# A change to a kernel

A Trainium2 kernel in Tile. Each change is traced through the code before it is run; then its result is given, and at the end why.

## The inputs

From the reference program:

~~~python
D_MODEL = 1024
BATCH = 1
SEQ = 512
DEPTH = 2
EPS = 1e-6
D_FF = 2816
Q_BLOCK = 128
NUM_BUCKETS = 32
MAX_DISTANCE = 1024
ROPE_THETA = 10000.0
NEG_BIG = -1e30
DIFF_HEADS = 4
DIFF_QK_DIM = 32
DIFF_V_DIM = 64
DIL_HEADS = 6
DIL_HEAD_DIM = 64
DIL_PATTERNS = ((128, 1), (512, 4), (2048, 16))
MLA_HEADS = 6
MLA_Q_RANK = 256
MLA_KV_RANK = 128
MLA_NOPE_DIM = 64
MLA_ROPE_DIM = 32
MLA_V_DIM = 64
DIFF_WIDTH = DIFF_HEADS * DIFF_V_DIM
DIL_WIDTH = DIL_HEADS * DIL_HEAD_DIM
MLA_WIDTH = MLA_HEADS * MLA_V_DIM
MIX_WIDTH = DIFF_WIDTH + DIL_WIDTH + MLA_WIDTH
BIAS_HEADS = DIFF_HEADS + DIL_HEADS
IN_SIZES = (DIFF_HEADS * 2 * DIFF_QK_DIM, DIFF_HEADS * 2 * DIFF_QK_DIM, DIFF_WIDTH,
            DIL_WIDTH, DIL_WIDTH, DIL_WIDTH,
            MLA_Q_RANK, MLA_KV_RANK + MLA_ROPE_DIM)
IN_WIDTH = sum(IN_SIZES)
kernel_name = 'hybrid_parallel_diff_dilated_mla_encoder'
_drawn_inputs = setup_inputs
def setup_inputs(seed: int = 0) -> dict:
    key = jax.random.key(seed)
    keys = iter(jax.random.split(key, 32))
    L = DEPTH
    def w(shape, fan_in):
        return jax.random.normal(next(keys), shape, jnp.float32) * fan_in ** -0.5
    def g(shape):
        return 1.0 + 0.05 * jax.random.normal(next(keys), shape, jnp.float32)
    return {
        'x': jax.random.normal(next(keys), (BATCH, SEQ, D_MODEL), jnp.float32),
        'rel_bias': 0.5 * jax.random.normal(next(keys), (NUM_BUCKETS, BIAS_HEADS), jnp.float32),
        'ffn1_norm': g((L, D_MODEL)),
        'ffn1_wg': w((L, D_MODEL, D_FF), D_MODEL),
        'ffn1_wu': w((L, D_MODEL, D_FF), D_MODEL),
        'ffn1_wd': w((L, D_FF, D_MODEL), D_FF),
        'mix_norm': g((L, D_MODEL)),
        'w_in': w((L, D_MODEL, IN_WIDTH), D_MODEL),
        'diff_q_norm': g((L, DIFF_QK_DIM)),
        'diff_k_norm': g((L, DIFF_QK_DIM)),
        'diff_lambda': 0.1 * jax.random.normal(next(keys), (L, 4, DIFF_QK_DIM), jnp.float32),
        'diff_subln': g((L, DIFF_V_DIM)),
        'dil_q_norm': g((L, DIL_HEAD_DIM)),
        'dil_k_norm': g((L, DIL_HEAD_DIM)),
        'mla_q_norm': g((L, MLA_Q_RANK)),
        'mla_q_up': w((L, MLA_Q_RANK, MLA_HEADS * (MLA_NOPE_DIM + MLA_ROPE_DIM)), MLA_Q_RANK),
        'mla_kv_norm': g((L, MLA_KV_RANK)),
        'mla_kv_up': w((L, MLA_KV_RANK, MLA_HEADS * (MLA_NOPE_DIM + MLA_V_DIM)), MLA_KV_RANK),
        'mla_qn': g((L, MLA_NOPE_DIM + MLA_ROPE_DIM)),
        'mla_kn': g((L, MLA_NOPE_DIM + MLA_ROPE_DIM)),
        'w_o': w((L, MIX_WIDTH, D_MODEL), MIX_WIDTH),
        'ffn2_norm': g((L, D_MODEL)),
        'ffn2_wg': w((L, D_MODEL, D_FF), D_MODEL),
        'ffn2_wu': w((L, D_MODEL, D_FF), D_MODEL),
        'ffn2_wd': w((L, D_FF, D_MODEL), D_FF),
    }
def setup_inputs(seed=0):
    import zlib
    import numpy as np
    out = dict(_drawn_inputs(seed))
    spreads = {}
    factors = {'diff_q_norm': 2.886,
     'dil_q_norm': 8.0,
     'dil_k_norm': 8.0,
     'mla_q_norm': 8.0,
     'mla_kv_norm': 7.051,
     'mla_qn': 8.0,
     'mla_kn': 8.0}
    for name, (base, spread) in spreads.items():
        noise = np.random.default_rng([zlib.crc32(name.encode()), seed]).standard_normal(out[name].shape)
        drawn = base * np.exp(spread * noise) if base else spread * noise
        out[name] = __import__('jax').numpy.asarray(drawn.astype(out[name].dtype))
    for name, factor in factors.items():
        out[name] = (out[name] * factor).astype(out[name].dtype)
    return out
~~~

## The kernel

This version passes the check below. Parts that the changes do not touch are left out, as marked.

~~~python
import math
from contextlib import ExitStack
import numpy as np
import concourse.bass as bass
import concourse.tile as tile
from concourse import mybir
from concourse.masks import make_identity
from concourse._compat import with_exitstack
F32 = mybir.dt.float32
F32R = mybir.dt.float32r
AF = mybir.ActivationFunctionType
ALU = mybir.AluOpType
AX = mybir.AxisListType
PSUM = bass.MemoryType.PSUM
DRAM = bass.MemoryType.DRAM
P = 128
D = 1024
S = 512
L = 2
FF = 2816
KD = D // P
NT = S // P
EPS = 1e-6
BIG = 3.0e38
DIFF_H, DIL_H, MLA_H = 4, 6, 6
HEADS = DIFF_H + DIL_H
C_DQ, C_DV, C_LQ, C_LV, C_MQ = 0, 512, 768, 1536, 1920
LAG_T, LAG_AV, PREP = 2, 3, 1
FF_GROUPS = (2, 4, 4, 4, 4, 4)
@with_exitstack
def encoder_kernel(ctx: ExitStack, tc, T: dict, out):
    nc = tc.nc
    cp = ctx.enter_context(tc.tile_pool(name="cp", bufs=1))
    sb = ctx.enter_context(tc.tile_pool(name="sb", bufs=1))
    ps = ctx.enter_context(tc.tile_pool(name="ps", bufs=2, space=PSUM))
    dr = ctx.enter_context(tc.tile_pool(name="dr", bufs=1, space=DRAM))
    uid = [0]
    def nm(s):
        uid[0] += 1
        return f"{s}_{uid[0]}"
    def bank(tag):
        return ps.tile([P, 512], F32, tag=tag, bufs=PS_BUFS[tag], name=nm("ps" + tag))
    def t2k(tag, bufs, dt=F32, shape=(P, 512)):
        return sb.tile(list(shape), dt, tag=tag, bufs=bufs, name=nm(tag))
    def small(tag, shape, bufs=3):
        return sb.tile(list(shape), F32, tag=tag, bufs=bufs, name=nm(tag))
    PS_BUFS = {"A": 2, "B": 2, "C": 1, "D": 2, "E": 1}
    N_XG, N_A, N_PT, N_RAW, N_W, N_QK = 16, 6, 2, 2, 4, 8
    def split(hi, lo, src, scale=None):
        if scale is None:
            nc.scalar.activation(hi, src, AF.Copy)
            nc.vector.tensor_tensor(out=lo, in0=src, in1=hi.bitcast(F32), op=ALU.subtract)
        else:
            nc.scalar.activation(hi, src, AF.Copy, scale=scale)
            nc.vector.scalar_tensor_tensor(
                out=lo, in0=src, scalar=scale, in1=hi.bitcast(F32), op0=ALU.mult, op1=ALU.subtract
            )
    def mm3(o, a, b):
        n = len(a)
        for i in range(n):
            (ah, al), (bh, bl) = a[i], b[i]
            nc.tensor.matmul(o, ah, bh, start=(i == 0), stop=False)
            nc.tensor.matmul(o, ah, bl, start=False, stop=False)
            nc.tensor.matmul(o, al, bh, start=False, stop=(i == n - 1))
    ident = cp.tile([P, P], F32, name="ident")
    make_identity(nc, ident)
    ones = cp.tile([P, P], F32, name="ones")
    nc.vector.memset(ones, 1.0)
    nhalf = cp.tile([P, 64], F32, name="nhalf")
    nc.gpsimd.memset(nhalf, -0.5)
    def rstd(dst, ssq, n, cols):
        nc.vector.tensor_scalar(dst, ssq, 1.0 / n, EPS, op0=ALU.mult, op1=ALU.add)
        nc.gpsimd.tensor_tensor(out=dst, in0=dst, in1=nhalf[:, :cols], op=ALU.pow)
    xtok = []
    for t in range(NT):
        xt_ = sb.tile([P, D], F32, tag="whi", bufs=N_W, name=nm("xtok"))
        nc.sync.dma_start(xt_, T["x"][0, t * P:(t + 1) * P, :])
        xtok.append(xt_)
    grow = sb.tile([P, P], F32, tag="zn", bufs=3, name="grow")
    nc.vector.memset(grow, 1.0)
    G_COL = {}
    r0 = 0
    for name in ("ffn1_norm", "mix_norm", "ffn2_norm", "mla_q_norm", "mla_kv_norm"):
        n = T[name].shape[1] // P
        nc.scalar.dma_start(grow[r0:r0 + L * n, :], T[name].rearrange("l (k p) -> (l k) p", p=P))
        G_COL[name] = (r0, n)
        r0 += L * n
    for name, rep, w in (("diff_q_norm", 3, 32), ("diff_k_norm", 3, 32), ("dil_q_norm", 2, 64),
                         ("dil_k_norm", 2, 64), ("mla_qn", 1, 64), ("mla_kn", 1, 64)):
        for j in range(rep):
            nc.scalar.dma_start(grow[r0:r0 + L, j * w:(j + 1) * w], T[name][:, 0:w])
        G_COL[name] = (r0, 1)
        r0 += L
    gT = cp.tile([P, P], F32, name="gT")
    pg = bank("D")
    nc.tensor.transpose(pg[:, :P], grow, ident)
    nc.vector.tensor_copy(gT, pg[:, :P])
    def gcol(name, l, k=0):
        a, n = G_COL[name]
        c = a + l * n + k
        return gT[:, c:c + 1]
    for name, sc in (("diff_q_norm", 32 ** -0.5), ("dil_q_norm", 64 ** -0.5), ("mla_qn", 96 ** -0.5)):
        a, _ = G_COL[name]
        nc.vector.tensor_scalar(gT[:, a:a + L], gT[:, a:a + L], sc, None, op0=ALU.mult)
    xT = [cp.tile([P, S], F32, name=f"xT{k}") for k in range(KD)]
    for k in range(KD):
        px = bank("ABCD"[k % 4])
        for t in range(NT):
            nc.tensor.transpose(px[:, t * P:(t + 1) * P], xtok[t][:, k * P:(k + 1) * P], ident)
        nc.vector.tensor_copy(xT[k], px)
    def norm_operand(name, l):
        xg, sq = [], None
        for k in range(KD):
            h = t2k("xg", N_XG, F32R)
            lo = t2k("xg", N_XG, F32R)
            split(h, lo, xT[k], gcol(name, l, k))
            xg.append((h, lo))
            s_ = t2k("qk", N_QK)
            nc.scalar.activation(s_, xT[k], AF.Square)
            if k == 0:
                sq = t2k("o", 3)
                nc.gpsimd.tensor_copy(sq, s_)
            else:
                nc.gpsimd.tensor_tensor(out=sq, in0=sq, in1=s_, op=ALU.add)
        pst = bank("C")
        for t in range(NT):
            nc.tensor.matmul(pst[:, t:t + 1], sq[:, t * P:(t + 1) * P], ones[:, 0:1], start=True, stop=True)
        r = small("r", [P, NT], 2)
        rstd(r, pst[:, 0:NT], D, NT)
        return xg, r
    def row_bcast(r):
        dg = t2k("qk", N_QK)
        for t in range(NT):
            nc.vector.tensor_scalar(dg[:, t * P:(t + 1) * P], ident, r[:, t:t + 1], None, op0=ALU.mult)
        pb = bank("E")
        nc.tensor.matmul(pb, ones, dg, start=True, stop=True)
        rb = t2k("o", 3)
        nc.vector.tensor_copy(rb, pb)
        return rb
    def wload(src, shape):
        raw = sb.tile(list(shape), F32, tag="raw", bufs=N_RAW, name=nm("raw"))
        nc.sync.dma_start(raw, src)
        return raw
    def wsplit(src, shape):
        h = sb.tile(list(shape), F32R, tag="whi", bufs=N_W, name=nm("whi"))
        lo = sb.tile(list(shape), F32R, tag="wlo", bufs=N_W, name=nm("wlo"))
        split(h, lo, src)
        return h, lo
    def ffn(l, pre, last):
        xg, r = norm_operand(pre + "_norm", l)
        rb = row_bcast(r)
        wg = T[pre + "_wg"][l].rearrange("(k p) c -> p k c", p=P)
        wu = T[pre + "_wu"][l].rearrange("(k p) c -> p k c", p=P)
        wd = T[pre + "_wd"][l].rearrange("(j p) c -> p j c", p=P)
        def gate_up(m, raws, aT):
            i = m % 2
            c = slice(i * P, (i + 1) * P)
            rg, ru = raws
            gh, gl = wsplit(rg[:, :, c], [P, KD, P])
            pG = bank("A")
            mm3(pG, [(gh[:, k, :], gl[:, k, :]) for k in range(KD)], xg)
            uh, ul = wsplit(ru[:, :, c], [P, KD, P])
            pU = bank("B")
            mm3(pU, [(uh[:, k, :], ul[:, k, :]) for k in range(KD)], xg)
            tg = t2k("qk", N_QK)
            nc.vector.tensor_tensor(out=tg, in0=pG, in1=rb, op=ALU.mult)
            sg = t2k("qk", N_QK)
            nc.scalar.activation(sg, tg, AF.Silu)
            tu = t2k("qk", N_QK)
            nc.vector.tensor_tensor(out=tu, in0=pU, in1=rb, op=ALU.mult)
            nc.vector.tensor_tensor(out=tu, in0=tu, in1=sg, op=ALU.mult)
            ah = t2k("a", N_A, F32R)
            al = t2k("a", N_A, F32R) if len(aT) < 2 else t2k("pt", N_PT, F32R)
            split(ah, al, tu)
            aT.append((ah, al))
        def down(m0, gn, aT, final):
            for dp in range(KD // 2):
                rw = wload(wd[:, m0:m0 + gn, 2 * dp * P:2 * (dp + 1) * P], [P, gn, 2 * P])
                for i in range(2):
                    d = 2 * dp + i
                    dh, dl = wsplit(rw[:, :, i * P:(i + 1) * P], [P, gn, P])
                    pY = bank("D")
                    mm3(pY, [(dh[:, j, :], dl[:, j, :]) for j in range(gn)], aT)
                    nc.vector.scalar_tensor_tensor(
                        out=xT[d], in0=pY, scalar=0.5, in1=xT[d], op0=ALU.mult, op1=ALU.add
                    )
                    if final and last:
                        store_out(d)
        m0, pending = 0, None
        for gn in FF_GROUPS:
            aT = []
            for m in range(m0, m0 + gn):
                if m % 2 == 0:
                    cols = slice(m * P, (m + 2) * P)
                    raws = (wload(wg[:, :, cols], [P, KD, 2 * P]), wload(wu[:, :, cols], [P, KD, 2 * P]))
                gate_up(m, raws, aT)
                if m % 2 == 1 and pending is not None:
                    down(*pending, False)
                    pending = None
            pending = (m0, gn, aT)
            m0 += gn
        down(*pending, True)
    def store_out(d):
        po = bank("ABCE"[d % 4])
        for t in range(NT):
            nc.tensor.transpose(po[:, t * P:(t + 1) * P], xT[d][:, t * P:(t + 1) * P], ident)
        o = t2k("qk", N_QK)
        nc.vector.tensor_copy(o, po)
        nc.scalar.dma_start(
            out[0, :, d * P:(d + 1) * P].rearrange("(t p) c -> p t c", p=P),
            o.rearrange("p (t c) -> p t c", t=NT),
        )
    drep, ropeC, ropeS = [], {}, {}
    nlam = cp.tile([P, L], F32, name="nlam")
    subg = cp.tile([P, L, 64], F32, name="subg")
    def setup():
        rb33 = cp.tile([33, HEADS], F32, name="rb33")
        nc.vector.memset(rb33, 0.0)
        nc.vector.memset(rb33[32:33, DIFF_H:HEADS], 1.0)
        nc.scalar.dma_start(rb33[0:32, :], T["rel_bias"])
        oh = sb.tile([33, 1024], F32, tag="zl", bufs=1, name="oh")
        nc.scalar.dma_start(oh, T["c_onehot"])
        vec = sb.tile([HEADS, 1024], F32, tag="zq", bufs=1, name="vec")
        for j in range(2):
            pv = bank("C")
            nc.tensor.matmul(pv[:HEADS, :], rb33, oh[:, j * 512:(j + 1) * 512], start=True, stop=True)
            nc.vector.tensor_copy(vec[:, j * 512:(j + 1) * 512], pv[:HEADS, :])
        dvec = dr.tile([HEADS, 1024], F32, name="dvec")
        nc.scalar.dma_start(dvec, vec)
        drep.extend(dr.tile([P, 1024], F32, name=f"drep{h}") for h in range(HEADS))
        for h in range(HEADS):
            nc.scalar.dma_start(drep[h], dvec[h:h + 1, :].to_broadcast([P, 1024]))
        lamb = sb.tile([P, L, 4, 32], F32, tag="zn", bufs=3, name="lamb")
        nc.scalar.dma_start(lamb, T["diff_lambda"][None, :, :, :].to_broadcast([P, L, 4, 32]))
        lpr = sb.tile([P, L, 2, 32], F32, tag="zn", bufs=3, name="lpr")
        nc.vector.tensor_tensor(out=lpr, in0=lamb[:, :, 0::2, :], in1=lamb[:, :, 1::2, :], op=ALU.mult)
        ldot = cp.tile([P, L, 2], F32, name="ldot")
        nc.vector.tensor_reduce(out=ldot, in_=lpr, axis=AX.X, op=ALU.add)
        lexp = cp.tile([P, L, 2], F32, name="lexp")
        nc.scalar.activation(lexp, ldot, AF.Exp)
        nc.vector.tensor_tensor(out=nlam, in0=lexp[:, :, 1], in1=lexp[:, :, 0], op=ALU.subtract)
        nc.scalar.dma_start(subg, T["diff_subln"][None, :, :].to_broadcast([P, L, 64]))
        for l in range(L):
            li = 0.8 - 0.6 * math.exp(-0.3 * (l + 1))
            nc.vector.tensor_scalar(nlam[:, l:l + 1], nlam[:, l:l + 1], -li, None, op0=ALU.add)
            nc.vector.tensor_scalar(subg[:, l, :], subg[:, l, :], 1.0 - li, None, op0=ALU.mult)
        cs = sb.tile([P, NT, 2, 16], F32, tag="zn", bufs=3, name="cs")
        nc.scalar.dma_start(cs, T["c_rope"].rearrange("(t p) a c -> p t a c", p=P))
        for nme in ("mla_qn", "mla_kn"):
            gr = sb.tile([P, L, 32], F32, tag="zn", bufs=3, name=nm("gr"))
            nc.scalar.dma_start(gr, T[nme][None, :, 64:96].to_broadcast([P, L, 32]))
            for l in range(L):
                c_ = cp.tile([P, NT, 2, 16], F32, name=nm("rc"))
                s_ = cp.tile([P, NT, 2, 16], F32, name=nm("rs"))
                for a in range(2):
                    g_ = gr[:, l, None, a * 16:(a + 1) * 16].to_broadcast([P, NT, 16])
                    nc.vector.tensor_tensor(out=c_[:, :, a, :], in0=cs[:, :, 0, :], in1=g_, op=ALU.mult)
                    g_ = gr[:, l, None, (1 - a) * 16:(2 - a) * 16].to_broadcast([P, NT, 16])
                    nc.vector.tensor_tensor(out=s_[:, :, a, :], in0=cs[:, :, 1, :], in1=g_, op=ALU.mult)
                nc.vector.tensor_scalar(s_[:, :, 0, :], s_[:, :, 0, :], -1.0, None, op0=ALU.mult)
                ropeC[nme, l], ropeS[nme, l] = c_, s_
    def toeplitz(h):
        b = sb.tile([P, 896], F32, tag="toe", bufs=2, name=nm("toe"))
        nc.scalar.dma_start(b, bass.AP(drep[h].tensor, drep[h].offset + 127, [[1023, P], [1, 896]]))
        return b
    def mixer(l):
        xg, r = norm_operand("mix_norm", l)
        win = T["w_in"][l].rearrange("(k p) c -> p k c", p=P)
        def project(c0, n, dst):
            wl_ = []
            def load():
                raw = wload(win[:, :, c0:c0 + n], [P, KD, n])
                for hh in range(2):
                    h, lo = wsplit(raw[:, hh * 4:(hh + 1) * 4, :], [P, 4, n])
                    wl_.extend((h[:, k, :], lo[:, k, :]) for k in range(4))
            def piece(t):
                if t == 0:
                    load()
                pp = bank("A")
                tk = slice(t * P, (t + 1) * P)
                mm3(pp[:, :n], [(a[:, tk], b[:, tk]) for a, b in xg], wl_)
                nc.scalar.activation(dst(t), pp[:, :n], AF.Copy, scale=r[:, t:t + 1])
            return [lambda t=t: piece(t) for t in range(NT)]
        def group_ssq(z, a0, ng, w, rs):
            def piece(t):
                s_ = sb.tile([P, ng, w], F32, tag="zsq", bufs=1, name=nm("zsq"))
                nc.scalar.activation(s_.rearrange("p g d -> p (g d)"), z[:, t, a0 * w:(a0 + ng) * w], AF.Square)
                nc.vector.tensor_reduce(out=rs[:, t, :], in_=s_, axis=AX.X, op=ALU.add)
            return [lambda t=t: piece(t) for t in range(NT)]
        def flat_rstd(rs, w):
            rf = rs.rearrange("p t g -> p (t g)")
            rstd(rf, rf, w, rf.shape[-1])
        def transpose4(zsel, rows, tag="C"):
            pt = bank(tag)
            for t in range(NT):
                nc.tensor.transpose(pt[:rows, t * P:(t + 1) * P], zsel(t), ident)
            return pt
        mixT = []
        def close_pair(o):
            pt = transpose4(lambda t: o[:, t, :], P)
            h = t2k("xg", N_XG, F32R)
            lo = t2k("xg", N_XG, F32R)
            split(h, lo, pt)
            mixT.append((h, lo))
        def norm_heads(z, g, w, rsg, rep):
            zn = sb.tile([P, NT, rep, w], F32, tag="zn", bufs=3, name=nm("zn"))
            for rp in range(rep):
                nc.gpsimd.tensor_tensor(
                    out=zn[:, :, rp, :], in0=z[:, :, g * w:(g + 1) * w],
                    in1=rsg.to_broadcast([P, NT, w]), op=ALU.mult,
                )
            return zn
# ... lines 313 to 316 left out
        zd = sb.tile([P, NT, 512], F32, tag="zd", bufs=1, name=nm("zd"))
# ... lines 318 to 324 left out
        vd = sb.tile([P, NT, 256], F32, tag="v1", bufs=1, name=nm("vd"))
# ... lines 326 to 328 left out
        def pair_of(key, h):
            if h % 2 == 0:
                o_cur[key] = sb.tile([P, NT, P], F32, tag="o", bufs=3, name=nm("o"))
            return o_cur[key]
        def diff_head(h):
# ... lines 334 to 336 left out
            qk = {}
            def prep(c, j):
                g = 2 * h + c
                gname = ("diff_q_norm", "diff_k_norm")[j]
# ... lines 341 to 353 left out
            def score(c, t, pS):
                nc.tensor.matmul(pS, qk[c, 0][:96, t * P:(t + 1) * P], qk[c, 1][:96, :], start=True, stop=True)
            hd.score = score
            hd.v = lambda kt: vd[:, kt, h * 64:(h + 1) * 64]
            def done(av, inv):
                o = pair_of("d", h)
                w = small("dw", [P, NT, 64], 1)
                nc.vector.tensor_tensor(out=w, in0=av, in1=inv, op=ALU.mult)
                w2 = small("dw2", [P, NT, 64], 1)
                nc.scalar.activation(w2, w, AF.Square)
                rr = small("drr", [P, NT], 2)
                nc.vector.tensor_reduce(out=rr, in_=w2, axis=AX.X, op=ALU.add)
                rstd(rr, rr, 64, NT)
                nc.vector.tensor_tensor(out=w, in0=w, in1=rr[:, :, None].to_broadcast([P, NT, 64]), op=ALU.mult)
                nc.vector.tensor_tensor(
                    out=o[:, :, (h % 2) * 64:(h % 2) * 64 + 64], in0=w,
                    in1=subg[:, l, None, :].to_broadcast([P, NT, 64]), op=ALU.mult,
                )
                if h % 2 == 1:
                    late.append(lambda: close_pair(o))
            hd.done = done
            return hd
        zl = sb.tile([P, NT, 768], F32, tag="zl", bufs=1, name=nm("zl"))
        vl = sb.tile([P, NT, 384], F32, tag="v2", bufs=1, name=nm("vl"))
        rsl = [small("rsl", [P, NT, 6], 2) for _ in range(2)]
        fill = []
        for j in range(3):
            fill += project(C_LQ + 256 * j, 256, lambda t, j=j: zl[:, t, 256 * j:256 * (j + 1)])
            if j:
                fill += group_ssq(zl, 6 * (j - 1), 6, 64, rsl[j - 1])
                fill.append(lambda j=j: flat_rstd(rsl[j - 1], 64))
        for j in range(2):
            fill += project(C_LV + 192 * j, 192, lambda t, j=j: vl[:, t, 192 * j:192 * (j + 1)])
        def scaled_out(key, h):
            def done(av, inv):
                o = pair_of(key, h)
                nc.vector.tensor_tensor(out=o[:, :, (h % 2) * 64:(h % 2) * 64 + 64], in0=av, in1=inv, op=ALU.mult)
                if h % 2 == 1:
                    late.append(lambda: close_pair(o))
            return done
        def dil_head(h):
            hd = Head()
            hd.bias = DIFF_H + h
            qk = {}
            def prep(j):
                zn = norm_heads(zl, j * 6 + h, 64, rsl[j][:, :, h:h + 1], 2)
                pt = transpose4(lambda t: zn[:, t].rearrange("p a b -> p (a b)"), P, "CA"[j])
                gc = gcol(("dil_q_norm", "dil_k_norm")[j], l)
                hi = t2k("qk", N_QK, F32R)
                if j == 0:
# ... lines 404 to 408 left out
                    qk[0] = hi
                else:
                    lo = t2k("qk", N_QK, F32R)
                    split(hi, lo, pt, gc)
                    qk[1], qk[2] = hi, lo
            hd.prep = [lambda j=j: prep(j) for j in range(2)]
            def score(c, t, pS):
                q = qk[0][:, t * P:(t + 1) * P]
                nc.tensor.matmul(pS, q, qk[1], start=True, stop=False)
                nc.tensor.matmul(pS, q, qk[2], start=False, stop=True)
            hd.score = score
            hd.v = lambda kt: vl[:, kt, h * 64:(h + 1) * 64]
            hd.done = scaled_out("l", h)
            return hd
        zm = sb.tile([P, NT, 416], F32, tag="zm", bufs=1, name=nm("zm"))
        for j in range(2):
            fill += project(C_MQ + 208 * j, 208, lambda t, j=j: zm[:, t, 208 * j:208 * (j + 1)])
        st = small("mst", [P, 3, NT], 1)
        rqc = small("rqc", [P, 2, NT], 1)
        lat = []
        def lat_stats():
            for t in range(NT):
                for i, (a, b) in enumerate(((0, 256), (256, 384), (384, 416))):
                    s_ = sb.tile([P, 256], F32, tag="zsq", bufs=1, name=nm("zsq"))
                    nc.scalar.activation(s_[:, :b - a], zm[:, t, a:b], AF.Square, accum_out=st[:, i, t:t + 1])
            for i, n in enumerate((256, 128)):
                nc.vector.tensor_scalar(rqc[:, i, :], st[:, i, :], 1.0 / n, EPS, op0=ALU.mult, op1=ALU.add)
            rqcf = rqc.rearrange("p a t -> p (a t)")
            nc.gpsimd.tensor_tensor(out=rqcf, in0=rqcf, in1=nhalf[:, :2 * NT], op=ALU.pow)
        def lat_operand(j):
            pt = transpose4(lambda t: zm[:, t, j * P:(j + 1) * P], P)
            hi = t2k("xg", N_XG, F32R)
            lo = t2k("xg", N_XG, F32R)
            split(hi, lo, pt, gcol("mla_q_norm", l, j) if j < 2 else gcol("mla_kv_norm", l))
            lat.append((hi, lo))
        fill.append(lat_stats)
        fill += [lambda j=j: lat_operand(j) for j in range(3)]
        zq = sb.tile([P, NT, MLA_H, 96], F32, tag="zq", bufs=1, name=nm("zq"))
        vm = sb.tile([P, NT, 384], F32, tag="v1", bufs=1, name=nm("vm"))
        zk = sb.tile([P, NT, MLA_H, 64], F32, tag="zd", bufs=1, name=nm("zk"))
        rq = [small("rsq", [P, NT, 3], 2) for _ in range(2)]
        rk = small("rsk", [P, NT, MLA_H], 1)
        def q_up():
            raw = wload(T["mla_q_up"][l].rearrange("(k p) c -> p k c", p=P), [P, 2, 576])
            for j in range(2):
                h_, l_ = wsplit(raw[:, :, 288 * j:288 * (j + 1)], [P, 2, 288])
                for t in range(NT):
                    tk = slice(t * P, (t + 1) * P)
                    pp = bank("A")
                    mm3(pp[:, :288], [(lat[k][0][:, tk], lat[k][1][:, tk]) for k in range(2)],
                        [(h_[:, k, :], l_[:, k, :]) for k in range(2)])
                    nc.scalar.activation(
                        zq[:, t, 3 * j:3 * j + 3, :].rearrange("p a b -> p (a b)"), pp[:, :288], AF.Copy,
                        scale=rqc[:, 0, t:t + 1],
                    )
        def kv_up():
            raw = wload(T["mla_kv_up"][l], [P, 768])
            for j in range(2):
                h_, l_ = wsplit(raw[:, 384 * j:384 * (j + 1)], [P, 384])
                for t in range(NT):
                    tk = slice(t * P, (t + 1) * P)
                    pp = bank("A")
                    mm3(pp[:, :384], [(lat[2][0][:, tk], lat[2][1][:, tk])], [(h_, l_)])
                    p3 = pp[:, :384].rearrange("p (h c) -> p h c", h=3)
                    nc.scalar.activation(
                        zk[:, t, 3 * j:3 * j + 3, :], p3[:, :, 0:64], AF.Copy, scale=rqc[:, 1, t:t + 1]
                    )
                    nc.vector.tensor_scalar(
                        vm[:, t, 192 * j:192 * (j + 1)].rearrange("p (h c) -> p h c", h=3), p3[:, :, 64:128],
                        rqc[:, 1, t:t + 1], None, op0=ALU.mult,
                    )
        def k_ssq():
            for t in range(NT):
                s_ = sb.tile([P, MLA_H, 64], F32, tag="zsq", bufs=1, name=nm("zsq"))
                nc.scalar.activation(s_, zk[:, t], AF.Square)
                nc.vector.tensor_reduce(out=rk[:, t, :], in_=s_, axis=AX.X, op=ALU.add)
            nc.vector.tensor_tensor(
                out=rk, in0=rk, in1=st[:, 2, :][:, :, None].to_broadcast([P, NT, MLA_H]), op=ALU.add
            )
            flat_rstd(rk, 96)
        kr = small("kr", [P, NT, 32], 1)
        kr2 = small("kr2", [P, NT, 32], 1)
        def rotary():
            c_, s_ = ropeC["mla_kn", l], ropeS["mla_kn", l]
            for a in range(2):
                nc.vector.tensor_tensor(
# ... lines 495 to 500 left out
            nc.vector.tensor_tensor(out=kr, in0=kr, in1=kr2, op=ALU.add)
            c_, s_ = ropeC["mla_qn", l], ropeS["mla_qn", l]
            rot = sb.tile([P, NT, MLA_H, 32], F32, tag="toe", bufs=2, name=nm("rot"))
            for a in range(2):
                nc.vector.tensor_tensor(
                    out=rot[:, :, :, 16 * a:16 * a + 16], in0=zq[:, :, :, 80 - 16 * a:96 - 16 * a],
                    in1=s_[:, :, None, a, :].to_broadcast([P, NT, MLA_H, 16]), op=ALU.mult,
                )
            for a in range(2):
                qs = zq[:, :, :, 64 + 16 * a:80 + 16 * a]
                nc.vector.tensor_tensor(
                    out=qs, in0=qs, in1=c_[:, :, None, a, :].to_broadcast([P, NT, MLA_H, 16]), op=ALU.mult
                )
            nc.vector.tensor_tensor(out=zq[:, :, :, 64:96], in0=zq[:, :, :, 64:96], in1=rot, op=ALU.add)
        fill += [q_up, kv_up]
        for j in range(2):
            fill += group_ssq(zq.rearrange("p t h c -> p t (h c)"), 3 * j, 3, 96, rq[j])
            fill.append(lambda j=j: flat_rstd(rq[j], 96))
        fill += [k_ssq, rotary]
        def mla_head(h):
            hd = Head()
            qk = {}
            def prep(j):
                zn = sb.tile([P, NT, 96], F32, tag="zn", bufs=3, name=nm("zn"))
                if j == 0:
                    nc.gpsimd.tensor_tensor(
                        out=zn, in0=zq[:, :, h, :], in1=rq[h // 3][:, :, h % 3:h % 3 + 1].to_broadcast([P, NT, 96]),
                        op=ALU.mult,
                    )
                else:
                    nc.gpsimd.tensor_tensor(
                        out=zn[:, :, 0:64], in0=zk[:, :, h, :],
                        in1=rk[:, :, h:h + 1].to_broadcast([P, NT, 64]), op=ALU.mult,
                    )
                    nc.gpsimd.tensor_tensor(
                        out=zn[:, :, 64:96], in0=kr, in1=rk[:, :, h:h + 1].to_broadcast([P, NT, 32]), op=ALU.mult
                    )
                pt = transpose4(lambda t: zn[:, t, :], 96, "CA"[j])
                hi = t2k("qk", N_QK, F32R)
                lo = t2k("qk", N_QK, F32R)
                split(hi[:96], lo[:96], pt[:96], gcol(("mla_qn", "mla_kn")[j], l)[:96])
                qk[j] = (hi, lo)
            hd.prep = [lambda j=j: prep(j) for j in range(2)]
            def score(c, t, pS):
                tk = slice(t * P, (t + 1) * P)
                mm3(pS, [(qk[0][0][:96, tk], qk[0][1][:96, tk])], [(qk[1][0][:96, :], qk[1][1][:96, :])])
            hd.score = score
            hd.v = lambda kt: vm[:, kt, h * 64:(h + 1) * 64]
            hd.done = scaled_out("m", h)
            return hd
        late = []
        heads = [diff_head(h) for h in range(DIFF_H)] + [dil_head(h) for h in range(DIL_H)]
        heads += [mla_head(h) for h in range(MLA_H)]
        units = [(hd, t) for hd in heads for t in range(NT)]
        exps, pts = {}, {}
        def stage_score(u):
            hd, t = u
            if t == 0:
                hd.sums = [small(f"sum{c}", [P, NT], 4) for c in range(hd.maps)]
                if hd.bias is not None:
                    hd.toe = toeplitz(hd.bias)
            es = []
            for c in range(hd.maps):
                pS = bank("B")
                hd.score(c, t, pS)
                mx = small("mx", [P, 1], 8)
                e = t2k("a", N_A)
                acc = hd.sums[c][:, t:t + 1]
                if hd.toe is not None:
                    nc.vector.tensor_tensor_reduce(
                        out=e, in0=pS, in1=hd.toe[:, 384 - P * t:896 - P * t], op0=ALU.add, op1=ALU.min,
                        scale=-1.0, scalar=BIG, accum_out=mx,
                    )
                    nc.scalar.activation(e, e, AF.Exp, bias=mx, scale=-1.0, accum_out=acc)
                else:
                    nc.vector.tensor_reduce(out=mx, in_=pS, axis=AX.X, op=ALU.max, negate=True)
                    nc.scalar.activation(e, pS, AF.Exp, bias=mx, accum_out=acc)
                es.append(e)
            if hd.maps == 2:
                rec = small("rec", [P, 1], 8)
                nc.vector.reciprocal(rec, hd.sums[1][:, t:t + 1])
                nc.vector.tensor_tensor(out=rec, in0=rec, in1=hd.sums[0][:, t:t + 1], op=ALU.mult)
                nc.vector.tensor_tensor(out=rec, in0=rec, in1=nlam[:, l:l + 1], op=ALU.mult)
                nc.vector.scalar_tensor_tensor(
                    out=es[0], in0=es[1], scalar=rec, in1=es[0], op0=ALU.mult, op1=ALU.add
                )
            exps[id(hd), t] = es[0]
        def stage_transpose(u):
            hd, t = u
            e = exps.pop((id(hd), t))
            pT = bank("D")
            for kt in range(NT):
                nc.tensor.transpose(pT[:, kt * P:(kt + 1) * P], e[:, kt * P:(kt + 1) * P], ident)
            pt = t2k("pt", N_PT)
            nc.scalar.activation(pt, pT, AF.Copy)
            pts[id(hd), t] = pt
        def stage_av(u):
            hd, t = u
            if t == 0:
                hd.av = bank("E")
            pt = pts.pop((id(hd), t))
            for kt in range(NT):
                nc.tensor.matmul(
                    hd.av[:, t * 64:(t + 1) * 64], pt[:, kt * P:(kt + 1) * P], hd.v(kt),
                    start=(kt == 0), stop=(kt == NT - 1),
                )
            if t == NT - 1:
                inv = small("inv", [P, NT])
                nc.vector.reciprocal(inv, hd.sums[0])
                hd.done(hd.av[:, :256].rearrange("p (t d) -> p t d", t=NT), inv[:, :, None].to_broadcast([P, NT, 64]))
        for f in heads[0].prep:
            f()
        n_diff = DIFF_H * NT
        total_fill = len(fill)
        for i in range(len(units) + LAG_AV):
            if i < len(units):
                hd, t = units[i]
                hi_ = heads.index(hd)
                stage_score(units[i])
                if hi_ + 1 < len(heads):
                    nx = heads[hi_ + 1].prep
                    for k in range(min(t * PREP, len(nx)), min((t + 1) * PREP, len(nx))):
                        nx[k]()
            if 0 <= i - LAG_T < len(units):
                stage_transpose(units[i - LAG_T])
            if 0 <= i - LAG_AV < len(units):
                stage_av(units[i - LAG_AV])
            if i < n_diff - NT:
                k0, k1 = (total_fill * j // (n_diff - NT) for j in (i, i + 1))
                for f in fill[k0:k1]:
                    f()
            elif late:
                late.pop(0)()
        while late:
            late.pop(0)()
        wo = T["w_o"][l].rearrange("(k p) c -> p k c", p=P)
        for dp in range(KD // 2):
            rw = wload(wo[:, :, 2 * dp * P:2 * (dp + 1) * P], [P, KD, 2 * P])
            for i in range(2):
                d = 2 * dp + i
                wh, wl_ = wsplit(rw[:, :, i * P:(i + 1) * P], [P, KD, P])
                pY = bank("A")
                mm3(pY, [(wh[:, k, :], wl_[:, k, :]) for k in range(KD)], mixT)
                nc.vector.tensor_tensor(out=xT[d], in0=pY, in1=xT[d], op=ALU.add)
    ctx.enter_context(tc.manual_schedule(engines={mybir.EngineType.SP}))
    for l in range(L):
        ffn(l, "ffn1", False)
        if l == 0:
            setup()
        mixer(l)
        ffn(l, "ffn2", l == L - 1)
def _shape_constants():
    rel = np.arange(1024) - 511
# ... lines 654 to 660 left out
    mult = (n <= 64).astype(int) + ((n <= 256) & (rel % 4 == 0)) + (rel % 16 == 0)
# ... lines 662 to 667 left out
_INS = ['x', 'rel_bias', 'ffn1_norm', 'ffn1_wg', 'ffn1_wu', 'ffn1_wd', 'mix_norm', 'w_in',
# ... lines 669 to 671 left out
_OUTS = [((1, S, D), 'float32')]
def kernel(**inputs):
    import concourse.bacc as _bacc
    from concourse.bass_utils import run_bass_kernel_spmd as _run
    nc = _bacc.Bacc("TRN2", target_bir_lowering=False, num_devices=1)
    arrays, args = {}, {}
    given = [(n, np.ascontiguousarray(inputs[n])) for n in _INS] + list(_shape_constants().items())
    for name, a in given:
        arrays[f"in_{name}_dram"] = a
        args[name] = nc.dram_tensor(
            f"in_{name}_dram", a.shape, mybir.dt.from_np(a.dtype), kind="ExternalInput"
        ).ap()
    outs = [
        nc.dram_tensor(f"out_{i}_dram", shape, mybir.dt.from_np(np.dtype(dt)), kind="ExternalOutput").ap()
        for i, (shape, dt) in enumerate(_OUTS)
    ]
    with tile.TileContext(nc) as tc:
        encoder_kernel(tc, args, outs[0])
    r = _run(nc, [arrays], core_ids=[0])
    got = tuple(r.results[0][f"out_{i}_dram"] for i in range(len(_OUTS)))
    return got[0]
~~~

## The check

Each version is built for the chip and then run in the instruction-level simulator with its race detector on. The run must end, and the outputs must be finite and agree with the reference within bounds. A version can fail by a data race, a semaphore race, a deadlock, NaN or inf, wrong values, a read of memory that it has not written, or a refusal by the build. The simulator fills memory that was never written with NaN and refuses most reads of bytes that still belong to an earlier tile. Tile gives a tile its slot at its first write; tiles of one tag take their slots in the order in which the code first writes them, while other ready work may be reordered; a deadlock over slots is found when the kernel is built.

## Change 1, to the kernel above

~~~diff
--- before.py
+++ after.py
@@ -25,6 +25,8 @@
 DIFF_H, DIL_H, MLA_H = 4, 6, 6
 HEADS = DIFF_H + DIL_H
 C_DQ, C_DV, C_LQ, C_LV, C_MQ = 0, 512, 768, 1536, 1920
+ET = mybir.EngineType
+MSET = {ET.PE}
 LAG_T, LAG_AV, PREP = 2, 3, 1
 FF_GROUPS = (2, 4, 4, 4, 4, 4)
 @with_exitstack
@@ -71,50 +73,60 @@
     def rstd(dst, ssq, n, cols):
         nc.vector.tensor_scalar(dst, ssq, 1.0 / n, EPS, op0=ALU.mult, op1=ALU.add)
         nc.gpsimd.tensor_tensor(out=dst, in0=dst, in1=nhalf[:, :cols], op=ALU.pow)
+    G_COL = {}
+    big = ("ffn1_norm", "mix_norm", "ffn2_norm", "mla_q_norm", "mla_kv_norm")
+    rep_gains = (("diff_q_norm", 3, 32), ("diff_k_norm", 3, 32), ("dil_q_norm", 2, 64),
+                 ("dil_k_norm", 2, 64), ("mla_qn", 1, 64), ("mla_kn", 1, 64))
+    def gain_columns(width, loads, eng):
+        rows = sb.tile([P, P], F32, tag="zn", bufs=3, name=nm("grow"))
+        nc.gpsimd.memset(rows, 1.0)
+        cols = cp.tile([P, width], F32, name=nm("gT"))
+        r0 = 0
+        for name, n, pieces in loads:
+            for dst, src in pieces:
+                eng.dma_start(rows[r0:r0 + n, dst], src)
+            G_COL[name] = (cols, r0, n // L)
+            r0 += n
+        pg = bank("E")
+        nc.tensor.transpose(pg[:, :P], rows, ident)
+        nc.vector.tensor_copy(cols, pg[:, :width])
+    def big_rows(name):
+        src = T[name].rearrange("l (k p) -> (l k) p", p=P)
+        return name, src.shape[0], [(slice(0, P), src)]
+    gain_columns(16, [big_rows("ffn1_norm")], nc.sync)
     xtok = []
     for t in range(NT):
         xt_ = sb.tile([P, D], F32, tag="whi", bufs=N_W, name=nm("xtok"))
         nc.sync.dma_start(xt_, T["x"][0, t * P:(t + 1) * P, :])
         xtok.append(xt_)
-    grow = sb.tile([P, P], F32, tag="zn", bufs=3, name="grow")
-    nc.vector.memset(grow, 1.0)
-    G_COL = {}
-    r0 = 0
-    for name in ("ffn1_norm", "mix_norm", "ffn2_norm", "mla_q_norm", "mla_kv_norm"):
-        n = T[name].shape[1] // P
-        nc.scalar.dma_start(grow[r0:r0 + L * n, :], T[name].rearrange("l (k p) -> (l k) p", p=P))
-        G_COL[name] = (r0, n)
-        r0 += L * n
-    for name, rep, w in (("diff_q_norm", 3, 32), ("diff_k_norm", 3, 32), ("dil_q_norm", 2, 64),
-                         ("dil_k_norm", 2, 64), ("mla_qn", 1, 64), ("mla_kn", 1, 64)):
-        for j in range(rep):
-            nc.scalar.dma_start(grow[r0:r0 + L, j * w:(j + 1) * w], T[name][:, 0:w])
-        G_COL[name] = (r0, 1)
-        r0 += L
-    gT = cp.tile([P, P], F32, name="gT")
-    pg = bank("D")
-    nc.tensor.transpose(pg[:, :P], grow, ident)
-    nc.vector.tensor_copy(gT, pg[:, :P])
+    r_first = cp.tile([P, NT], F32, name="r_first")
+    for t in range(NT):
+        junk = sb.tile([P, D], F32, tag="wlo", bufs=N_W, name=nm("junk"))
+        nc.scalar.activation(junk, xtok[t], AF.Square, accum_out=r_first[:, t:t + 1])
+    rstd(r_first, r_first, D, NT)
     def gcol(name, l, k=0):
-        a, n = G_COL[name]
+        cols, a, n = G_COL[name]
         c = a + l * n + k
-        return gT[:, c:c + 1]
-    for name, sc in (("diff_q_norm", 32 ** -0.5), ("dil_q_norm", 64 ** -0.5), ("mla_qn", 96 ** -0.5)):
-        a, _ = G_COL[name]
-        nc.vector.tensor_scalar(gT[:, a:a + L], gT[:, a:a + L], sc, None, op0=ALU.mult)
+        return cols[:, c:c + 1]
     xT = [cp.tile([P, S], F32, name=f"xT{k}") for k in range(KD)]
     for k in range(KD):
-        px = bank("ABCD"[k % 4])
+        px = bank("ABCDABDE"[k])
         for t in range(NT):
             nc.tensor.transpose(px[:, t * P:(t + 1) * P], xtok[t][:, k * P:(k + 1) * P], ident)
-        nc.vector.tensor_copy(xT[k], px)
-    def norm_operand(name, l):
-        xg, sq = [], None
+        if k % 2:
+            nc.scalar.activation(xT[k], px, AF.Copy)
+        else:
+            nc.vector.tensor_copy(xT[k], px)
+    def norm_operand(name, l, r=None):
+        xg = []
         for k in range(KD):
             h = t2k("xg", N_XG, F32R)
             lo = t2k("xg", N_XG, F32R)
             split(h, lo, xT[k], gcol(name, l, k))
             xg.append((h, lo))
+        if r is not None:
+            return xg, r
+        for k in range(KD):
             s_ = t2k("qk", N_QK)
             nc.scalar.activation(s_, xT[k], AF.Square)
             if k == 0:
@@ -146,8 +158,8 @@
         lo = sb.tile(list(shape), F32R, tag="wlo", bufs=N_W, name=nm("wlo"))
         split(h, lo, src)
         return h, lo
-    def ffn(l, pre, last):
-        xg, r = norm_operand(pre + "_norm", l)
+    def ffn(l, pre, last, r=None):
+        xg, r = norm_operand(pre + "_norm", l, r)
         rb = row_bcast(r)
         wg = T[pre + "_wg"][l].rearrange("(k p) c -> p k c", p=P)
         wu = T[pre + "_wu"][l].rearrange("(k p) c -> p k c", p=P)
@@ -214,24 +226,31 @@
     nlam = cp.tile([P, L], F32, name="nlam")
     subg = cp.tile([P, L, 64], F32, name="subg")
     def setup():
+        gain_columns(38, [big_rows(n) for n in big[1:]], nc.gpsimd)
+        gain_columns(12, [
+            (n, L, [(slice(j * w, (j + 1) * w), T[n][:, 0:w]) for j in range(rep)]) for n, rep, w in rep_gains
+        ], nc.gpsimd)
+        for name, sc in (("diff_q_norm", 32 ** -0.5), ("dil_q_norm", 64 ** -0.5), ("mla_qn", 96 ** -0.5)):
+            cols, a, _ = G_COL[name]
+            nc.vector.tensor_scalar(cols[:, a:a + L], cols[:, a:a + L], sc, None, op0=ALU.mult)
         rb33 = cp.tile([33, HEADS], F32, name="rb33")
         nc.vector.memset(rb33, 0.0)
         nc.vector.memset(rb33[32:33, DIFF_H:HEADS], 1.0)
-        nc.scalar.dma_start(rb33[0:32, :], T["rel_bias"])
+        nc.gpsimd.dma_start(rb33[0:32, :], T["rel_bias"])
         oh = sb.tile([33, 1024], F32, tag="zl", bufs=1, name="oh")
-        nc.scalar.dma_start(oh, T["c_onehot"])
+        nc.gpsimd.dma_start(oh, T["c_onehot"])
         vec = sb.tile([HEADS, 1024], F32, tag="zq", bufs=1, name="vec")
         for j in range(2):
             pv = bank("C")
             nc.tensor.matmul(pv[:HEADS, :], rb33, oh[:, j * 512:(j + 1) * 512], start=True, stop=True)
             nc.vector.tensor_copy(vec[:, j * 512:(j + 1) * 512], pv[:HEADS, :])
         dvec = dr.tile([HEADS, 1024], F32, name="dvec")
-        nc.scalar.dma_start(dvec, vec)
+        nc.gpsimd.dma_start(dvec, vec)
         drep.extend(dr.tile([P, 1024], F32, name=f"drep{h}") for h in range(HEADS))
         for h in range(HEADS):
-            nc.scalar.dma_start(drep[h], dvec[h:h + 1, :].to_broadcast([P, 1024]))
+            nc.gpsimd.dma_start(drep[h], dvec[h:h + 1, :].to_broadcast([P, 1024]))
         lamb = sb.tile([P, L, 4, 32], F32, tag="zn", bufs=3, name="lamb")
-        nc.scalar.dma_start(lamb, T["diff_lambda"][None, :, :, :].to_broadcast([P, L, 4, 32]))
+        nc.gpsimd.dma_start(lamb, T["diff_lambda"][None, :, :, :].to_broadcast([P, L, 4, 32]))
         lpr = sb.tile([P, L, 2, 32], F32, tag="zn", bufs=3, name="lpr")
         nc.vector.tensor_tensor(out=lpr, in0=lamb[:, :, 0::2, :], in1=lamb[:, :, 1::2, :], op=ALU.mult)
         ldot = cp.tile([P, L, 2], F32, name="ldot")
@@ -239,16 +258,16 @@
         lexp = cp.tile([P, L, 2], F32, name="lexp")
         nc.scalar.activation(lexp, ldot, AF.Exp)
         nc.vector.tensor_tensor(out=nlam, in0=lexp[:, :, 1], in1=lexp[:, :, 0], op=ALU.subtract)
-        nc.scalar.dma_start(subg, T["diff_subln"][None, :, :].to_broadcast([P, L, 64]))
+        nc.gpsimd.dma_start(subg, T["diff_subln"][None, :, :].to_broadcast([P, L, 64]))
         for l in range(L):
             li = 0.8 - 0.6 * math.exp(-0.3 * (l + 1))
             nc.vector.tensor_scalar(nlam[:, l:l + 1], nlam[:, l:l + 1], -li, None, op0=ALU.add)
             nc.vector.tensor_scalar(subg[:, l, :], subg[:, l, :], 1.0 - li, None, op0=ALU.mult)
         cs = sb.tile([P, NT, 2, 16], F32, tag="zn", bufs=3, name="cs")
-        nc.scalar.dma_start(cs, T["c_rope"].rearrange("(t p) a c -> p t a c", p=P))
+        nc.gpsimd.dma_start(cs, T["c_rope"].rearrange("(t p) a c -> p t a c", p=P))
         for nme in ("mla_qn", "mla_kn"):
             gr = sb.tile([P, L, 32], F32, tag="zn", bufs=3, name=nm("gr"))
-            nc.scalar.dma_start(gr, T[nme][None, :, 64:96].to_broadcast([P, L, 32]))
+            nc.gpsimd.dma_start(gr, T[nme][None, :, 64:96].to_broadcast([P, L, 32]))
             for l in range(L):
                 c_ = cp.tile([P, NT, 2, 16], F32, name=nm("rc"))
                 s_ = cp.tile([P, NT, 2, 16], F32, name=nm("rs"))
@@ -612,27 +631,28 @@
             f()
         n_diff = DIFF_H * NT
         total_fill = len(fill)
-        for i in range(len(units) + LAG_AV):
-            if i < len(units):
-                hd, t = units[i]
-                hi_ = heads.index(hd)
-                stage_score(units[i])
-                if hi_ + 1 < len(heads):
-                    nx = heads[hi_ + 1].prep
-                    for k in range(min(t * PREP, len(nx)), min((t + 1) * PREP, len(nx))):
-                        nx[k]()
-            if 0 <= i - LAG_T < len(units):
-                stage_transpose(units[i - LAG_T])
-            if 0 <= i - LAG_AV < len(units):
-                stage_av(units[i - LAG_AV])
-            if i < n_diff - NT:
-                k0, k1 = (total_fill * j // (n_diff - NT) for j in (i, i + 1))
-                for f in fill[k0:k1]:
-                    f()
-            elif late:
+        with tc.manual_schedule(engines=MSET):
+            for i in range(len(units) + LAG_AV):
+                if i < len(units):
+                    hd, t = units[i]
+                    hi_ = heads.index(hd)
+                    stage_score(units[i])
+                    if hi_ + 1 < len(heads):
+                        nx = heads[hi_ + 1].prep
+                        for k in range(min(t * PREP, len(nx)), min((t + 1) * PREP, len(nx))):
+                            nx[k]()
+                if 0 <= i - LAG_T < len(units):
+                    stage_transpose(units[i - LAG_T])
+                if 0 <= i - LAG_AV < len(units):
+                    stage_av(units[i - LAG_AV])
+                if i < n_diff - NT:
+                    k0, k1 = (total_fill * j // (n_diff - NT) for j in (i, i + 1))
+                    for f in fill[k0:k1]:
+                        f()
+                elif late:
+                    late.pop(0)()
+            while late:
                 late.pop(0)()
-        while late:
-            late.pop(0)()
         wo = T["w_o"][l].rearrange("(k p) c -> p k c", p=P)
         for dp in range(KD // 2):
             rw = wload(wo[:, :, 2 * dp * P:2 * (dp + 1) * P], [P, KD, 2 * P])
@@ -644,7 +664,7 @@
                 nc.vector.tensor_tensor(out=xT[d], in0=pY, in1=xT[d], op=ALU.add)
     ctx.enter_context(tc.manual_schedule(engines={mybir.EngineType.SP}))
     for l in range(L):
-        ffn(l, "ffn1", False)
+        ffn(l, "ffn1", False, r_first if l == 0 else None)
         if l == 0:
             setup()
         mixer(l)
~~~

### Trace

1. The diff, in its order.
- Globals: adds `ET` and `MSET = {ET.PE}`.
- Gains: `gT` becomes `gain_columns` tiles (pool `cp`, widths 16, 38, 12). Rows go through tag `zn` (3 slots), the transpose through bank `E`, and `G_COL` now holds triples.
- `r_first`: four Square activations over `xtok` with `accum_out`, junk in tag `wlo` (4 slots), then `rstd`.
- `xT`: banks "ABCDABDE"; odd k is evacuated by the scalar engine.
- `norm_operand`/`ffn`: an optional `r`, and the square loop is split off.
- `setup`: two `gain_columns` calls, the scaling moved here, DMAs moved from scalar to gpsimd.
- `mixer`: the unit loop and the `late` drain sit inside `tc.manual_schedule(engines=MSET)`.
- Last loop: passes `r_first` for l == 0.

2. Gain indices. The first call loads L*8 = 16 rows into width 16. The second loads `mix_norm` 16, `ffn2_norm` 16, `mla_q_norm` 4, `mla_kv_norm` 2, which is 38. The third loads 6 names of 2 rows, which is 12. `n // L` gives 8, 8, 8, 2, 1 and 1, so `c = a + l * n + k` stays inside each tile. The memset covers all of `rows` before the DMAs, so the transpose reads nothing unwritten. Readers of the later names sit in `mixer` and in ffn2, both emitted after `setup()`. The indices agree.

3. `r_first`. Is the layout the one that `row_bcast` wants? `xtok[t]` has tokens on partitions and 1024 features free, so `accum_out=r_first[:, t:t + 1]` is a per-token sum of squares, as the old matmul with `ones` gave. `rstd(r_first, r_first, D, NT)` runs in place over 4 columns, and `nhalf[:, :4]` matches. `xtok` holds 4 `whi` slots and is released after the transposes; `junk` holds `wlo` slots with no reader. With `r` given, the early return skips `sq`; without it, `sq` is assigned at k == 0. Values agree.

4. Transposes at the start. Banks A, B and D have two slots, C and E one. C is taken at k = 2 only and E at k = 7, after the first `pg`, which is evacuated by `nc.vector.tensor_copy(cols, pg[:, :width])`. ScalarE may read PSUM and write SBUF. No bank is held.

5. `setup` on gpsimd queues. The DMAs are plain or broadcast-source, no transpose, and none touches PSUM. `dvec` is written and then read by DMAs on one queue; the Trainium skill's page "DMA: Bandwidth & Descriptors" says one queue does not order them and that the completion semaphore must be awaited. `dvec` and `drep` are pool tiles, so Tile places those waits; `toeplitz` still reads through `drep[h].tensor`, unchanged by this diff. `zn` rows are released by their transposes. Nothing fails here on the printed lines.

6. The manual section. It fixes the tensor engine's order to code order inside the loop. Question: does any tile in the section need a slot whose release depends on a tensor instruction that is later in code order? Before, ready tensor work could move ahead; now it cannot.

7. Rolling tags by code order. `pt` (2): written at i for unit i-2, consumed at i+1, so two are live. `a` (6): in diff units two new tiles plus one each from the two previous units, four live. `E` (1): `hd.av` runs from t = 0 to t = 3 and `done` reads it at once; the next head's t = 0 comes one trip later. `qk` (8) for mla: 4 per head, current plus next. `xg` (16): the projections finish before `lat_operand` in code order. These can run sequentially.

8. The single-slot tags that are reused: `vd = sb.tile([P, NT, 256], F32, tag="v1", bufs=1, ...)` and `vm = sb.tile([P, NT, 384], F32, tag="v1", bufs=1, ...)`. `vm` gets its slot at its first write, in `kv_up`; that requires every reader of `vd` to finish. Readers of `vd`: `hd.v = lambda kt: vd[:, kt, h * 64:(h + 1) * 64]`, used by the matmuls of `stage_av` for all four diff heads.

9. When is `kv_up` emitted? Count `fill`: three `project` lists give 12, two `group_ssq` give 8, two `flat_rstd` give 2, making 22; the two V projections 8, making 30; `zm` 8, making 38; `lat_stats` 39; three `lat_operand` 42; `q_up` is index 42 and `kv_up` index 43; then 10 for the q sums, `k_ssq` and `rotary`, total 56. `n_diff - NT` = 12. Trip i = 0 takes 0..3; trip 9 takes 56*9//12 = 42 up to 56*10//12 = 46, thus `q_up`, `kv_up` and two more; trip 11 takes 51..55. `kv_up` is emitted at i = 9.

10. When does `vd` end? The last diff unit is 15 (head 3, t = 3), and `stage_av(units[i - LAG_AV])` reaches it at i = 18. At the close of trip 9 only units 0..6 have had `stage_av`; units 7..15 come later in tensor order.

11. Walk `kv_up` with j = 0. t = 0: `pp = bank("A")`, matmuls, `nc.scalar.activation(zk...)`, then `nc.vector.tensor_scalar(vm[:, t, ...], p3[:, :, 64:128], ...)`. This vector write waits for the `v1` slot, that is, for `stage_av` of unit 15. So the first `pp` stays held. t = 1: the second slot of `A` is filled and held likewise. t = 2: `bank("A")` has `PS_BUFS["A"]` = 2 slots, both held, so the matmul waits for the first `pp` to be released.

12. Close the cycle: the t = 2 matmul waits for the t = 0 evacuation into `vm`; that waits for `vd`; that waits for the tensor matmuls of i = 10..18; those stand behind the t = 2 matmul in the fixed order. Could another engine break it? `vm` is written only after `vd` is free, and every remaining read of `vd` is a tensor matmul in the section. In the version before, those matmuls could go ahead of `kv_up`'s third bank. No path remains.

13. Another single-slot sharing: `zk` shares `zd` with the diff projections, whose readers in `prep` at i = 10 and 11 also come after `kv_up`. Diff `prep` is partly left out; its `norm_heads` work is on gpsimd, which is not pinned, so this is at most a second wait. The finding in step 12 does not need it. `_shape_constants` does not matter.

14. Weighing: the gain, `r_first` and DMA hunks hold up. The pinned tensor order makes a slot cycle on `v1` and bank `A` at trip 9 of layer 0, on every schedule that keeps code order. A deadlock over slots is found when the kernel is built, so the forecast is that the build stops with a deadlock, before any value is computed.

Verdict before the run: it deadlocks (chance of passing: 4 in 100).

### Result

The version deadlocked.

~~~text
DeadlockException: Deadlock detected!
Tile zn_899_4874 (needed by I-4875, InstTensorTensor from kernel.py::327) is waiting for a slot of tag 'zn' of pool 'sb' (bufs=3); all of that tag's slots are held by zn_841_4682, zn_861_4748, zn_884_4826.
Tile psA_824_4619 (needed by I-4620, InstMatmult from kernel.py::64) is waiting for a slot of tag 'A' of pool 'ps' (bufs=2); all of that tag's slots are held by psA_822_4607, psA_823_4613.
Tile whi_1337_6352 (needed by I-6354, InstActivation from kernel.py::53) is waiting for a slot of tag 'whi' of pool 'sb' (bufs=4); all of that tag's slots are held by whi_1330_6290, whi_1333_6320, whi_820_4603, whi_826_4631.
Tile vm_563_3189 (needed by I-4612, InstTensorScalarPtr from kernel.py::495) is waiting for a slot of tag 'v1' of pool 'sb' (bufs=1); all of that tag's slots are held by vd_545_3066.
Tile raw_1350_6474 (needed by I-6475, InstDMACopy from kernel.py::154) is waiting for a slot of tag 'raw' of pool 'sb' (bufs=2); all of that tag's slots are held by raw_1336_6350, raw_1343_6412.
Tile toe_930_4968 (needed by I-4969, InstDMACopy from kernel.py::283) is waiting for a slot of tag 'toe' of pool 'sb' (bufs=2); all of that tag's slots are held by toe_759_4365, toe_876_4807.
If the tiles on a line above must be live at the same time, raise bufs= for their tag or give some of them another tag.
  line 708, in kernel: with tile.TileContext(nc) as tc:
~~~

## Trying a fix

Steps 8 to 12 of the trace found this fault: `vm_563_3189` waits for the `v1` slot of `vd_545_3066`, and `psA_824_4619` waits behind `psA_822_4607` and `psA_823_4613`. The repair must emit `kv_up` after the last `stage_av` that reads `vd`, at i = 18.

~~~diff
--- before.py
+++ after.py
@@ -532,9 +532,9 @@
                 )
             nc.vector.tensor_tensor(out=zq[:, :, :, 64:96], in0=zq[:, :, :, 64:96], in1=rot, op=ALU.add)
-        fill += [q_up, kv_up]
+        fill.append(q_up)
         for j in range(2):
             fill += group_ssq(zq.rearrange("p t h c -> p t (h c)"), 3 * j, 3, 96, rq[j])
             fill.append(lambda j=j: flat_rstd(rq[j], 96))
-        fill += [k_ssq, rotary]
+        mla_tail = [kv_up, k_ssq, rotary]
         def mla_head(h):
             hd = Head()
@@ -646,4 +646,7 @@
                 if 0 <= i - LAG_AV < len(units):
                     stage_av(units[i - LAG_AV])
+                if i == n_diff + LAG_AV:
+                    for f in mla_tail:
+                        f()
                 if i < n_diff - NT:
                     k0, k1 = (total_fill * j // (n_diff - NT) for j in (i, i + 1))
~~~

At i = 19 every read of `vd` and `zd` is earlier in code order, so both slots can pass on under the pinned tensor order. The MLA head preparation starts at i = 36, after the moved work. Six `lat` tiles now overlap four `mixT` tiles in `xg`, ten of 16; no space is added. `rot` still finds a `toe` slot. The left-out lines and faults hidden behind the deadlock, such as the moved DMAs, remain the risk. Chance of passing: 81 in 100.

The patched version passed the check.

The run confirms that emitting `kv_up` after the diff heads ends the deadlock with the tensor engine still pinned; it was not run on a chip. The patch cures the fault and gives up emitting that work among the diff heads. "Six `lat` tiles now overlap" is false: `q_up` last reads four of them at i = 9. Nor "must" `kv_up` move: a free slot for `vm` would break the wait too.

## Why change 1 failed

A slot passes on only after its tile's last use; the message shows `vm_563_3189` waiting for the slot that `vd_545_3066` holds. That pinning means code order is inferred from the code and agrees with the message and the passing run. Before change 1 the same early `kv_up` passed, because ready tensor work could be reordered past it.

On a chip. The build stops while the instructions are being ordered, so no program exists and nothing reaches a chip.

The trace in hindsight. Steps 9 to 12 decided it, and their counts hold. Steps 6 and 12 rested on an inferred meaning of `manual_schedule`, which the message supports. Step 13 rested partly on the left-out diff `prep`; its possible second wait on `zd` is not among the waiting tiles, and the patched version emits `zk` later as well.

The gain, `r_first` and DMA lines of steps 2 to 5 were not run in the simulator with the first version, whose build stopped before anything ran. The patched version leaves them as they are and passed.

To carry over. When a change pins an engine to code order, take each tag whose tiles outnumber its slots and check whether a tile's first write is emitted after the last use of the tile whose slot it takes, where that use is on the pinned engine or waits for it. If not, count the slots that the blocked work holds: it is a deadlock when the pinned engine comes to wait for that work before it reaches what that last use needs.
